# A change to a kernel

A Trainium2 kernel in raw Bass. Each change is traced through the code before it is run; then its result is given, and at the end why.

## The inputs

From the reference program:

~~~python
D_MODEL = 1024
BATCH = 1
SEQ = 256
DEPTH = 2
GRID_W = 64
D_MIX = D_MODEL
GROUP_W = D_MIX // 4
HEAD_DIM = 64
CONV_A_WIDTH = 31
GQA_HEADS = GROUP_W // HEAD_DIM
GQA_KV_HEADS = 2
CHUNK = 128
SGU_GROUPS = GROUP_W // HEAD_DIM
SGU_GROUP_DIM = GROUP_W // SGU_GROUPS
MLA_HEADS = GROUP_W // HEAD_DIM
MLA_Q_LORA = 3 * D_MODEL // 16
MLA_KV_LORA = D_MODEL // 8
MLA_NOPE = 64
MLA_ROPE = 32
MLA_V = GROUP_W // MLA_HEADS
Q_BLOCK = 128
ROPE_THETA = 10000.0
D_FF = 2816
FFN_CONV_WIDTH = 3
DEEPNORM_ALPHA = (2 * DEPTH) ** 0.25
DEEPNORM_BETA = (8 * DEPTH) ** -0.25
LN_EPS = 1e-5
RMS_EPS = 1e-6
SPLIT_SIZES = (2 * GROUP_W,
               GQA_HEADS * HEAD_DIM,
               GQA_KV_HEADS * HEAD_DIM,
               GQA_KV_HEADS * HEAD_DIM,
               2 * GROUP_W,
               MLA_Q_LORA,
               MLA_KV_LORA,
               MLA_ROPE)
D_IN_PROJ = sum(SPLIT_SIZES)
FFN_RESIDUAL = 0.5
SSD_HEADS = 16
SSD_HEAD_DIM = 64
SSD_GROUPS = 2
BLOCK = 128
def setup_inputs(seed=0):
    out = dict(first_inputs(seed))
    for name, value in second_inputs(seed + 1).items():
        if name != "x":
            out[name + "_2"] = value
    return out
def setup_inputs(seed=0):
    import zlib
    import numpy as np
    out = dict(_drawn_inputs(seed))
    spreads = {}
    factors = {'conv_a_b': 6.826,
     'ln_a_g': 8.0,
     'ln_a_b': 8.0,
     'qk_norm_q': 8.0,
     'qk_norm_k': 8.0,
     'sgu_ln_g': 8.0,
     'sgu_ln_b': 8.0,
     'sgu_b': 8.0,
     'mla_q_norm': 8.0,
     'mla_kv_norm': 8.0,
     'ffn_conv_b': 5.047,
     'mem_norm_2': 7.318,
     'mem_knorm_2': 8.0,
     'ssd_conv_b_2': 3.876,
     'attn_bqkv_2': 4.558,
     'attn_qnorm_2': 7.924,
     'attn_knorm_2': 8.0,
     'attn_sinks_2': 117.503,
     'attn_bo_2': 4.145,
     'xattn_norm_2': 8.0,
     'xattn_qnorm_2': 8.0}
    for name, (base, spread) in spreads.items():
        noise = np.random.default_rng([zlib.crc32(name.encode()), seed]).standard_normal(out[name].shape)
        drawn = base * np.exp(spread * noise) if base else spread * noise
        out[name] = __import__('jax').numpy.asarray(drawn.astype(out[name].dtype))
    for name, factor in factors.items():
        out[name] = (out[name] * factor).astype(out[name].dtype)
    return out
~~~

## The kernel

This version passes the check below. Parts that the changes do not touch are left out, as marked.

~~~python
from contextlib import ExitStack
import numpy as np
import concourse.bass as bass
from concourse import mybir
ALU = mybir.AluOpType
ACT = mybir.ActivationFunctionType
F32 = mybir.dt.float32
F32R = mybir.dt.float32r
AX_X = mybir.AxisListType.X
P = 128
T = 256
TT = T // P
D = 1024
KT = D // P
# ... lines 15 to 18 left out
UNIT = 2048
RING = 3
# ... lines 21 to 26 left out
MEM_HEADS = 4
# ... lines 28 to 43 left out
def constants():
    cols, total = constant_columns()
# ... lines 46 to 91 left out
    at, w = cols["mla_rot"]
# ... lines 93 to 103 left out
    pick = np.zeros((16, 16, P))
    for h in range(16):
        pick[h, h] = 1.0
# ... lines 107 to 119 stand in the diff
        groups.append([(f"ffn_conv_w{l}a", 88)])
        groups.append([(f"ffn_conv_w{l}b", 44), (f"ffn_conv_b{l}", 44)])
    where = {}
    for g, rows in enumerate(groups):
# ... lines 124 to 128 left out
    return len(groups), where
RAW_UNITS = {"mla0": "m0.mv", "mla1": "m1.mv", "pool": "spo3"}
# ... lines 131 to 135 left out
def weight_units():
    units = [(f"mem{j}", 1) for j in range(8)]
# ... lines 138 to 151 left out
    for n, (name, dmas) in enumerate(units):
        landed[n % RING] += 16 * dmas
        raw = name in RAW_UNITS
# ... lines 155 to 160 left out
    def next(self, sem, k=1):
        key = id(sem)
        self.value[key] = self.value.get(key, 0) + k
        if self.turn is None:
            return self.value[key]
        assert key in self.per, "a semaphore that the loop doesn't declare"
        return self.turn * self.per[key] + self.value[key]
# ... lines 168 to 179 left out
    def claim(self, bank, name):
        self.fills[bank] += 1
        assert name not in self.of, name
        self.of[name] = (bank, self.fills[bank])
        return self.fills[bank]
# ... lines 185 to 218 left out
def mixed_block_kernel(nc, inp, consts, mem_dram, out, upto=None):
    cols, ncols = constant_columns()
    ngroups, prow = parameter_rows()
    place = weight_units()
    names = Names()
    with ExitStack() as ctx:
        def sb(name, shape, dt=F32):
            return ctx.enter_context(nc.sbuf_tensor(name, shape, dt))
        def sem(name):
            return ctx.enter_context(nc.semaphore(name))
        bank = [ctx.enter_context(nc.psum_tensor(f"bank{b}", [P, HALF], F32)) for b in range(8)]
        raw = sb("raw", [P, RING, UNIT])
# ... lines 231 to 240 left out
        con = sb("con", [P, cols["pick"][0]])
        par = sb("par", [P, ngroups, P])
        wide = sb("wide", [P, 2, D])
        st = sb("st", [P, 64])
        eps = sb("eps", [P, 2])
        bn = sb("bn", [P, TT, 2, 6])
        mv = sb("mv", [P, TT, 2])
        sd = sb("sd", [P, TT])
# ... lines 249 to 256 left out
        work = sb("work", [P, WORK])
        top = {}
# ... lines 259 to 328 left out
        x_raw = carve("xat", KT, T)
        x_sq = carve("xat", KT, T)
        x_sd = carve("xat", 4, T, at=0)
        x_q = x_raw
# ... lines 333 to 338 stand in the diff
        def cst(name):
            a, w = cols[name]
            return con[:, a:a + w]
        def par_col(name, i=0):
            g, at, _ = prow[name]
            return par[:, g, at + i:at + i + 1]
# ... lines 345 to 349 left out
        mem_ready = sem("mem_ready")
        mem_out = sem("mem_out")
        mem_in = sem("mem_in")
# ... lines 353 to 359 stand in the diff
        x_in = sem("x_in")
        memx_in = sem("memx_in")
        wide_in = sem("wide_in")
# ... lines 363 to 365 left out
        z_ready = sem("z_ready")
        sd_ready = sem("sd_ready")
        var_ready = sem("var_ready")
# ... lines 369 to 376 left out
        norm_ready = sem("norm_ready")
# ... lines 378 to 397 left out
        vec_step = sem("vec_step")
# ... lines 399 to 401 left out
        RESIDUAL = {("mix_norm_2", l): (f"ffn1.{l}", 0.5) for l in range(2)}
        RESIDUAL |= {("xattn_norm_2", 0): ("ssd.out", 1.0), ("xattn_norm_2", 1): ("swa.out", 1.0)}
        RESIDUAL |= {("ffn2_norm_2", l): (f"xo{l}", 1.0) for l in range(2)}
# ... lines 405 to 414 stand in the diff
                    src = inp["ffn_conv_w"][int(name[-2])].rearrange("k (j p) -> (k j) p", p=P)
                    src = src[0:88] if name[-1] == "a" else src[88:132]
                elif name.startswith("ffn_conv_b"):
                    src = inp["ffn_conv_b"][int(name[-1])].rearrange("(j p) -> j p", p=P)
                elif name == "ssd_conv_w_2":
                    src = inp[key][0].rearrange("k (j p) -> (k j) p", p=P)
                elif name in ("qk_norm_q", "qk_norm_k", "attn_qnorm_2", "attn_knorm_2"):
                    for e in range(2):
                        loads.append((stage[at:at + n, g, 64 * e:64 * e + 64], inp[key]))
                    continue
                elif name == "mla_q_norm":
                    for l in range(2):
                        loads.append((stage[at + 2 * l:at + 2 * l + 1, g, :], inp[key][l:l + 1, 0:P]))
                        loads.append((stage[at + 2 * l + 1:at + 2 * l + 2, g, 0:64], inp[key][l:l + 1, P:192]))
                    continue
                elif name == "attn_bqkv_2":
                    src = inp[key][0, 0:1280].rearrange("(j p) -> j p", p=P)
                elif len(inp[key].shape) == 1:
                    src = inp[key].rearrange("(j p) -> j p", p=P)
                else:
# ... lines 435 to 441 stand in the diff
            SMALL_AT[phase] = at
        split_order = [name for name in place if place[name][3] is not None]
        def split_waits(q):
            n, slot, value, _ = place[split_order[q]]
# ... lines 446 to 471 left out
        def _(pe):
            seen = Count()
            mm = pe.matmul
            def claim(b, name):
                n = names.claim(b, name)
                if n >= 2:
                    pe.wait_ge(bank_drained[b], n - 1)
                return bank[b]
            def taken(name):
                b, n = names.of[name]
                pe.wait_ge(bank_drained[b], n)
# ... lines 483 to 487 left out
            def raw_weights(name):
                _, slot, value, _ = place[name]
# ... lines 490 to 519 left out
            def pair_fm(unit, b, name):
                w = weights(unit, (KT, 256))
                dst = claim(b, name)
                first = First()
# ... lines 524 to 526 left out
            def pair_tm(unit, b, name):
                w = weights(unit, (KT, 256))
                dst = claim(b, name)
                first = First()
# ... lines 531 to 533 left out
            def turn(src, tag):
                for b in range(4):
                    claim(b, f"{tag}.t{b}")
                for tt in range(TT):
                    pe.wait_ge(z_ready, seen.next(z_ready))
# ... lines 539 to 547 left out
            def out_rows(units, tag, bias=None):
# ... lines 549 to 556 left out
                for u, unit in enumerate(units):
                    pe.wait_ge(act_split, seen.next(act_split))
                    w = weights(unit, (2, D))
                    first = First()
                    end = u == len(units) - 1
                    for tt in range(TT):
                        for r in range(2):
                            for h in range(2):
                                b = 4 + 2 * tt + h
                                for p, (s, v) in enumerate(PASSES):
                                    ins = first(mm(bank[b][:, :], act[s][:, u % 2, r, P * tt:P * tt + P],
                                                   w[v][:, r, HALF * h:HALF * h + HALF],
                                                   start=u == 0 and r == 0 and p == 0 and bias is None,
                                                   stop=end and r == 1 and p == 2))
# ... lines 571 to 597 stand in the diff
                claim(b, f"{tag}.ms{h}")
                for c in range(2):
                    ins = mm(bank[b][:, 0:T], cst("mean256"), sq[:, 2 * h + c, :], start=c == 0, stop=c == 1)
                ins.then_inc(bank_full[b], 1)
# ... lines 602 to 604 left out
            def ffn_any(tag, prev):
                turned(prev)
                have = seen.next(act_split, 0)
                unit_names = [n for n, _ in ffn_units(tag)]
# ... lines 609 to 612 left out
                def up_pair(k, b, turns):
                    w = split_unit(k, turns, KT)
                    first = First()
# ... lines 616 to 626 left out
                def down(k, c, turns, last=False):
                    pe.wait_ge(act_split, have + c + 1 if turns is None else turns * 2 + have + c + 1)
                    w = split_unit(k, turns, 2)
                    first = First()
# ... lines 631 to 658 left out
            def attention(heads, tag, prob=prob):
# ... lines 660 to 668 left out
                def transposes(h, d):
# ... lines 670 to 672 left out
                    for s in range(TT):
                        for t in range(TT):
                            if P * s >= d["keys"][t]:
                                continue
                            dst = T * s + P * t - (P if s and d["keys"][0] < T else 0)
# ... lines 678 to 704 left out
            def mixer(l):
# ... lines 706 to 712 left out
                first = First()
# ... lines 714 to 722 left out
                first = First()
# ... lines 724 to 736 left out
                pe.wait_ge(norm_ready, seen.next(norm_ready))
# ... lines 738 to 748 left out
                first = First()
# ... lines 750 to 812 left out
            def ssd():
# ... lines 814 to 855 left out
                first = First()
                for k in range(4):
# ... lines 858 to 860 left out
                    src = mix[:, 8 + 2 * k:10 + 2 * k, :]
# ... lines 862 to 902 left out
            def swa():
# ... lines 904 to 907 left out
                first = First()
                pe.wait_ge(small_in, SMALL_AT["swa"])
                for tt in range(TT):
                    dst = bank[2][:, 256 * tt:256 * tt + 256]
# ... lines 912 to 922 left out
                pe.wait_ge(norm_ready, seen.next(norm_ready))
# ... lines 924 to 933 left out
                pe.wait_ge(norm_ready, seen.next(norm_ready, 4))
# ... lines 935 to 939 left out
            def xattn(l):
# ... lines 941 to 946 left out
                pe.wait_ge(norm_ready, seen.next(norm_ready, 4))
# ... lines 948 to 953 left out
        def _(act):
            seen = Count()
            def step(ins):
                ins.then_inc(act_step, 1)
                act.wait_ge(act_step, seen.next(act_step))
            def full(name):
                b, n = names.of[name]
                act.wait_ge(bank_full[b], n)
                return bank[b]
            def taken(name):
                b, n = names.of[name]
                act.wait_ge(bank_drained[b], n)
            def drained(name, ins):
                ins.then_inc(bank_drained[names.of[name][0]], 1)
            def copy(dst, src):
                return act.activation(dst, src, ACT.Copy)
            split_next = [0]
            def split():
                q = split_next[0]
                split_next[0] += 1
                slot, value, begun, n = split_waits(q)
                act.wait_ge(landed[slot], value)
                if begun is not None:
                    act.wait_ge(unit_passed, begun)
                copy(w_hi[:, q % RING, 0:n], raw[:, slot, 0:n]).then_inc(hi_ready, 1)
            def split_in_loop(tag, k, turn):
# ... lines 980 to 983 left out
                copy(w_hi[:, q % RING, :], raw[:, slot, :]).then_inc(hi_ready, 1)
            def take_stream(tag, gain, bias=None):
                for b in range(4):
                    full(f"{tag}.t{b}")
                    for j in range(2):
                        k = 2 * b + j
                        ins = act.activation((xt_hi if bias is None else xt_raw)[:, k, :],
                                             bank[b][:, T * j:T * j + T], ACT.Identity,
                                             scale=gain(k), bias=0.0 if bias is None else bias(k))
                    ins.then_inc(xhi_ready, 1)
            def out_rows(units):
# ... lines 995 to 1023 stand in the diff
                    if 1 <= j <= 4:
                        b = full(f"memk{j - 1}")
                        drained(f"memk{j - 1}", copy(mem_k[:, 2 * j - 2:2 * j, :], b[:, :]))
# ... lines 1027 to 1041 stand in the diff
            def deviation(tag, h):
                b = full(f"{tag}.ms{h}")
                drained(f"{tag}.ms{h}", act.activation(x_sd[:, h, :], b[:, 0:T], ACT.Sqrt, bias=eps[:, 1:2]))
            def norm(tag, l):
                if tag in ("mix", "ffn"):
                    for tt in range(TT):
                        act.wait_ge(var_ready, seen.next(var_ready))
                        act.activation(sd[:, tt:tt + 1], mv[:, tt, 1:2], ACT.Sqrt,
                                       bias=eps[:, 0:1]).then_inc(sd_ready, 1)
                    if (tag, l) == ("ffn", 1):
                        return
                    take_stream(f"{tag}{l}", lambda k: par_col(f"ln_{tag}_g", KT * l + k),
                                lambda k: par_col(f"ln_{tag}_b", KT * l + k))
# ... lines 1055 to 1057 left out
            def rms_of_stream(tag, l):
                for tt in range(TT):
                    if (tag, l) == ("ffn1_norm_2", 0):
                        act.wait_ge(var_ready, seen.next(var_ready))
# ... lines 1062 to 1065 left out
                    act.activation(sd[:, tt:tt + 1], st[:, tt:tt + 1], ACT.Sqrt, scale=1.0 / D,
                                   bias=eps[:, 1:2]).then_inc(sd_ready, 1)
# ... lines 1068 to 1116 left out
            def attention(heads, tag, prob=prob):
                def result(h):
                    d = heads[h]
                    if d["last"]:
                        g = sum(e["last"] for e in heads[:h])
                        b = full(f"{tag}.o{g}")
                        if len(d["v"]) == 2:
                            drained(f"{tag}.o{g}", copy(mix[:, d["tile"]:d["tile"] + 2, :], b[:, :]))
                        else:
                            drained(f"{tag}.o{g}", copy(mix[:, d["tile"], :], b[:, 0:T]))
                for h, d in enumerate(heads):
                    act.wait_ge(max_ready, seen.next(max_ready))
                    b = full(f"{tag}.s{h}")
                    for t in range(TT):
                        at, n = d["at"][t], d["keys"][t]
                        src = b if d["slope"] is None else prob[:, h % prob.shape[1], :]
# ... lines 1133 to 1137 left out
                    else:
                        act.activation(sinkexp[:, h % 2, :], nmax[:, h % 2, :], ACT.Exp,
                                       bias=w_sink[:, 0, h:h + 1]).then_inc(exp_ready, 1)
# ... lines 1141 to 1147 left out
            def turned_probs(h, heads, tag):
                b = full(f"{tag}.p{h}")
                n = sum(heads[h]["keys"])
                drained(f"{tag}.p{h}", copy(prob_t[:, h % 2, 0:n], b[:, 0:n]))
            def mixer(l):
# ... lines 1153 to 1160 left out
                drained(f"{t}.q", copy(g_raw[:, 0:2, :], b[:, :]))
# ... lines 1162 to 1164 left out
                drained(f"{t}.kv", copy(g_v[:, :, :], b[:, T:2 * T]))
# ... lines 1166 to 1177 left out
                drained(f"{t}.cq", copy(m_c[0:64, 1, :], b[0:64, T:2 * T]))
# ... lines 1179 to 1181 left out
                drained(f"{t}.ckv", copy(m_kr[64:96, :], b[64:96, T:2 * T]))
                b = full(f"{t}.qms")
                drained(f"{t}.qms", act.activation(g_sd[:, 0:2, :], b[:, :], ACT.Sqrt, bias=eps[:, 1:2]))
                b = full(f"{t}.kms")
                drained(f"{t}.kms", act.activation(g_sd[:, 2, :], b[:, 0:T], ACT.Sqrt, bias=eps[:, 1:2]))
# ... lines 1187 to 1193 left out
                drained(f"{t}.cms", act.activation(m_sd[:, 1, :], b[:, T:2 * T], ACT.Sqrt, scale=1.0 / 128,
                                                   bias=eps[:, 1:2]))
                act.wait_ge(var_ready, seen.next(var_ready))
                act.activation(sd[:, 0:TT], mv[:, :, 1], ACT.Sqrt, bias=eps[:, 0:1]).then_inc(sd_ready, 1)
# ... lines 1198 to 1212 left out
                for j in range(2):
                    ins = act.activation(mix[:, j, :], a_acc[:, j, :], ACT.Silu, scale=par_col("ln_a_g", 2 * l + j),
                                         bias=par_col("ln_a_b", 2 * l + j))
# ... lines 1216 to 1219 left out
            def ssd():
# ... lines 1221 to 1244 left out
                for k in range(4):
# ... lines 1246 to 1253 left out
                    drained(f"sp{k}", ins)
                for tt in range(TT):
                    for h in range(2):
                        b = full(f"sxt{tt}{h}")
                        drained(f"sxt{tt}{h}", copy(s_xtok[:, tt, HALF * h:HALF * h + HALF], b[:, :]))
                b = full("sbt")
                drained("sbt", copy(s_btok[:, :, :], b[:, 0:2 * P]))
# ... lines 1261 to 1269 left out
                for g in range(2):
                    b = full(f"sst{g}")
                    drained(f"sst{g}", copy(s_state[:, g, :], b[:, :]))
# ... lines 1273 to 1275 left out
                for tt in range(TT):
# ... lines 1277 to 1283 left out
                    act.activation(st[:, 16 + 2 * tt:18 + 2 * tt], st[:, 8 + 2 * tt:10 + 2 * tt], ACT.Sqrt,
                                   scale=1.0 / HALF, bias=eps[:, 1:2]).then_inc(sd_ready, 1)
# ... lines 1286 to 1296 left out
            def swa():
                def projected(j):
                    b = full(f"w{j}")
                    for e in range(2):
                        k = 2 * j + e
                        ins = act.activation(w_raw[:, k, :], b[:, T * e:T * e + T], ACT.Identity,
                                             bias=par_col("attn_bqkv_2", k))
# ... lines 1304 to 1307 left out
                def deviation_of(j):
                    b = full(f"wms{j}")
                    drained(f"wms{j}", act.activation(w_sq[:, 2 * j:2 * j + 2, :], b[:, :], ACT.Sqrt,
                                                      bias=eps[:, 1:2]))
# ... lines 1312 to 1316 left out
                drained("wv", copy(w_v[:, :, :], b[:, :]))
# ... lines 1318 to 1320 left out
                for kt in range(2):
                    b = full(f"wk{kt}")
                    drained(f"wk{kt}", copy(w_k[:, 2 * kt:2 * kt + 2, :], b[:, :]))
# ... lines 1324 to 1331 left out
            def xattn(l):
                split()
                for j in range(5):
                    if j < 3:
                        split()
                    if j < 4:
                        b = full(f"xq{l}.{j}")
                        drained(f"xq{l}.{j}", copy(x_raw[:, 2 * j:2 * j + 2, :], b[:, :]))
# ... lines 1340 to 1348 left out
        def _(dve):
            seen = Count()
            def step(ins):
                ins.then_inc(vec_step, 1)
                dve.wait_ge(vec_step, seen.next(vec_step))
            def full(name):
                b, n = names.of[name]
                dve.wait_ge(bank_full[b], n)
                return bank[b]
            def taken(name):
                b, n = names.of[name]
                dve.wait_ge(bank_drained[b], n)
            def drained(name, ins):
                ins.then_inc(bank_drained[names.of[name][0]], 1)
            def stt(out, in0, scalar, in1, op0, op1):
                return dve.scalar_tensor_tensor(out=out, in0=in0, scalar=scalar, in1=in1, op0=op0, op1=op1)
# ... lines 1365 to 1367 left out
                return ap.unsqueeze(1).broadcast_to([ap.shape[0], n, ap.shape[1]])
            def over(ap, n):
                return ap.unsqueeze(2).broadcast_to([ap.shape[0], ap.shape[1], n])
# ... lines 1371 to 1376 stand in the diff
                slot, _, _, n = split_waits(q)
                dve.wait_ge(hi_ready, q + 1)
                tt_(w_lo[:, q % RING, 0:n], raw[:, slot, 0:n], w_hi[:, q % RING, 0:n].bitcast(F32),
                    ALU.subtract).then_inc(unit_split, 1)
            def split_in_loop(tag, k, turn):
# ... lines 1382 to 1384 left out
                tt_(w_lo[:, q % RING, :], raw[:, slot, :], w_hi[:, q % RING, :].bitcast(F32),
                    ALU.subtract).then_inc(unit_split, 1)
            def split_operand(side, src):
                step(dve.tensor_copy(act_hi[:, side, :, :], src))
                tt_(act_lo[:, side, :, :], src, act_hi[:, side, :, :].bitcast(F32),
                    ALU.subtract).then_inc(act_split, 1)
            def out_rows(units, written):
                def pair(u):
                    written[u]()
                    if u >= 2:
                        dve.wait_ge(unit_passed, place[units[u - 2]][0] + 2)
# ... lines 1396 to 1405 stand in the diff
                    if biased:
                        part = slice(2 * b, 2 * b + 2)
                        step(dve.tensor_copy(xt_hi[:, part, :], xt_raw[:, part, :]))
                        ins = tt_(xt_lo[:, part, :], xt_raw[:, part, :], xt_hi[:, part, :].bitcast(F32), ALU.subtract)
                    else:
                        for j in range(2):
                            k = 2 * b + j
                            ins = stt(xt_lo[:, k, :], bank[b][:, T * j:T * j + T], gain(k),
                                      xt_hi[:, k, :].bitcast(F32), ALU.mult, ALU.subtract)
                    drained(f"{tag}.t{b}", ins)
            def stats(tt, src):
                for h in range(2):
                    ins = dve.bn_stats(bn[:, tt, h, :], src[:, HALF * h:HALF * h + HALF])
                step(ins)
                dve.bn_aggr(mv[:, tt, :], bn[:, tt, :, :]).then_inc(var_ready, 1)
            def center_scale(tt, dst, src):
# ... lines 1422 to 1437 stand in the diff
                dve.memset(eps[:, 1:2], RMS_EPS)
                dve.memset(a_pad[:, :, :], 0.0)
                dve.memset(zero[:, :], 0.0).then_inc(ready, 1)
                for tt in range(TT):
                    dve.wait_ge(sd_ready, seen.next(sd_ready))
# ... lines 1443 to 1462 stand in the diff
                    b = full(f"{name}.{tt}{h}")
                    part = x[:, tt, HALF * h:HALF * h + HALF]
                    if factor is None:
                        ins = stt(part, part, ALPHA, b[:, :], ALU.mult, ALU.add)
                    else:
                        ins = stt(part, b[:, :], factor, part, ALU.mult, ALU.add)
                    drained(f"{name}.{tt}{h}", ins)
            def norm(tag, l):
                if tag in ("mix", "ffn"):
                    dve.wait_ge(x_done, seen.next(x_done))
                    for tt in range(TT):
# ... lines 1474 to 1476 left out
                        stats(tt, x[:, tt, :])
                    if (tag, l) == ("ffn", 1):
                        dve.wait_ge(wide_in, 32 * 5)
                        for tt in range(TT):
                            step(center_scale(tt, z[:, tt, :], x[:, tt, :]))
                            step(tt_(z[:, tt, :], z[:, tt, :], wide[:, 0, :], ALU.mult))
                            tt_(x[:, tt, :], z[:, tt, :], wide[:, 1, :], ALU.add).then_inc(wide_used, 1)
                        dve.wait_ge(wide_used, 4 + TT)
# ... lines 1485 to 1490 stand in the diff
                    dve.memset(st[:, 32:33], 0.0).then_inc(var_ready, 1)
                    dve.memset(st[:, 33:34], 0.0).then_inc(var_ready, 1)
                else:
                    for tt in range(TT):
                        residual(tag, l, tt)
                for tt in range(TT):
                    dve.wait_ge(sd_ready, seen.next(sd_ready))
# ... lines 1498 to 1508 stand in the diff
                    b, n = names.of[f"{tag}.g{c}"]
                    dve.wait_ge(bank_drained[b], n if turn is None else turn + n)
                    b, n = names.of[f"{tag}.u{c}"]
# ... lines 1512 to 1527 left out
            def convffn(l):
# ... lines 1529 to 1531 left out
                def taps(c, name, dst, tile0, turn):
                    dve.wait_ge(center_ready, seen.next(center_ready))
                    b, n = names.of[name]
                    for g, side in ((wa, 0), (wb, 1)):
                        for j in range(2):
# ... lines 1537 to 1539 left out
                            src = bank[b][:, T * j:T * j + T - 1] if side == 0 else bank[b][:, T * j + 1:T * j + T]
# ... lines 1541 to 1605 left out
            def mixer(l):
# ... lines 1607 to 1615 left out
                for j in range(2):
                    dve.tensor_scalar(a_acc[:, j, :], a_pad[:, j, 0:T], par[:, g, j:j + 1],
                                      par_col("conv_a_b", 2 * l + j), ALU.mult, ALU.add).then_inc(vec_step, 1)
                done = seen.next(vec_step, 2)
                for tap0 in range(1, TAPS_A, 6):
                    with dve.Fori(0, 3, 1) as i:
                        for k in range(2):
                            for j in range(2):
                                dve.wait_ge(vec_step, i * 4 + done - 1 + 2 * k + j)
# ... lines 1625 to 1627 left out
                    done = seen.next(vec_step, 12)
                    split()
                dve.wait_ge(vec_step, done)
# ... lines 1631 to 1635 left out
                stt(g_raw[:, 2, :], g_raw[:, 2, :], par_col("qk_norm_k", l), g_sd[:, 2, :],
                    ALU.mult, ALU.mult).then_inc(norm_ready, 1)
                dve.wait_ge(norm_ready, seen.next(norm_ready))
# ... lines 1639 to 1644 left out
                ins.then_inc(var_ready, 1)
# ... lines 1646 to 1652 left out
                dve.wait_ge(sd_ready, seen.next(sd_ready))
# ... lines 1654 to 1695 left out
            def ssd():
# ... lines 1697 to 1717 left out
                stt(s[1], s[0], -1.0, s[0], ALU.mult, ALU.min).then_inc(dt_step, 1)
# ... lines 1719 to 1792 left out
                for tt in range(TT):
                    dve.wait_ge(sd_ready, seen.next(sd_ready))
# ... lines 1795 to 1799 left out
                    ins.then_inc(z_ready, 1)
# ... lines 1801 to 1810 left out
            def swa():
# ... lines 1812 to 1816 left out
                for j in (4, 0, 1, 2, 3):
# ... lines 1818 to 1820 left out
                    step(dve.reciprocal(w_sq[:, 2 * j:2 * j + 2, :], w_sq[:, 2 * j:2 * j + 2, :]))
                    gain = par_col("attn_qnorm_2" if j < 4 else "attn_knorm_2")
                    stt(w_q[:, 2 * j:2 * j + 2, :], w_raw[:, 2 * j:2 * j + 2, :], gain, w_sq[:, 2 * j:2 * j + 2, :],
                        ALU.mult, ALU.mult).then_inc(norm_ready, 1)
                seen.next(norm_ready, 5)
                attention(attention_heads("swa", dict(q=w_q, k=w_k, v=w_v, tile=0)), "w", w_prob)
                def outputs(u):
                    return lambda: [taken(f"w.o{2 * u + j}") for j in range(2)]
                out_rows([f"swaout{j}" for j in range(4)], [outputs(u) for u in range(4)])
# ... lines 1830 to 1836 stand in the diff
                         [lambda u=u: taken(f"x{l}.o{u}") for u in range(4)])
            def store():
                for tt in range(TT):
# ... lines 1840 to 1843 left out
        def _(pool):
            seen = Count()
            def step(ins):
                ins.then_inc(pool_step, 1)
                pool.wait_ge(pool_step, seen.next(pool_step))
            def full(name):
                b, n = names.of[name]
                pool.wait_ge(bank_full[b], n)
            def load_wide(gain, bias):
                for i, src in enumerate((gain, bias)):
                    pool.dma_start(wide[:, i, :], src.partition_broadcast(P)).then_inc(wide_in, 16)
                seen.next(wide_in, 32)
            def apply_wide(next_load):
                pool.wait_ge(wide_in, seen.next(wide_in, 0))
                for tt in range(TT):
                    pool.wait_ge(z_ready, seen.next(z_ready))
# ... lines 1860 to 1867 left out
            def start():
                load_wide(inp["ln_in_g"], inp["ln_in_b"])
                seen.next(z_ready, TT)
                pool.wait_ge(mem_ready, 4)
# ... lines 1872 to 1905 left out
            def ssd():
# ... lines 1907 to 1912 left out
                for k, w in enumerate(POOL_WINDOWS):
                    b, n = names.of[f"sp{k}"]
                    pool.wait_ge(bank_drained[b], n)
                    src, bufs, shift = p_u, (p_a, p_b), 1
                    while shift < w:
                        dst = bufs[0]
                        step(pool.tensor_tensor(out=dst[:, :, POOL_PAD:], in0=src[:, :, POOL_PAD:],
                                                in1=src[:, :, POOL_PAD - shift:POOL_PAD + T - shift], op=ALU.add))
                        src, bufs, shift = dst, bufs[::-1], 2 * shift
# ... lines 1922 to 1939 left out
            def swa():
                full("w4")
                pool.dma_start(w_bias[0:1, 0:D], inp["attn_bo_2"][0:1, :]).then_inc(small_in, 16)
                pool.dma_start(w_bias[0:1, D:D + 256], inp["attn_bqkv_2"][0:1, 1280:1536]).then_inc(small_in, 16)
# ... lines 1944 to 1954 left out
        def _(sp):
# ... lines 1956 to 1962 left out
            def turn_for(name):
                n = place[name][0]
                if n >= RING:
                    before = order[n - RING]
                    if before in RAW_UNITS:
                        b, k = names.of[RAW_UNITS[before]]
                        sp.wait_ge(bank_full[b], k)
                    else:
                        sp.wait_ge(unit_split, place[before][3] + 1)
                return landed[place[name][1]]
            def columns(name, w, c0, n):
                s = turn_for(name)
                sp.dma_start(slot(name, n), source(w, c0, n)).then_inc(s, 16)
            def rows(name, w, r0, nr=2):
                s = turn_for(name)
# ... lines 1978 to 1989 stand in the diff
                    columns(f"in{l}.{j}", w, 256 * j, 256)
                columns(f"in{l}.6", w, 1536, 256)
                columns(f"in{l}.7", w, 1728, 160)
                name = f"mla{l}"
                s, k = turn_for(name), place[name][1]
                sp.dma_start(raw[:, k, 0:384], inp["mla_w_uq"][l, 0:P, :]).then_inc(s, 16)
                sp.dma_start(raw[0:64, k, 384:768], inp["mla_w_uq"][l, P:192, :]).then_inc(s, 16)
                sp.dma_start(raw[:, k, 768:1280], inp["mla_w_ukv"][l]).then_inc(s, 16)
                sp.dma_start(raw[:, k, 1280:1792].rearrange("p (g q) -> p g q", g=4),
# ... lines 1999 to 2001 left out
            def stream_ffn(tag, w_up, w_down):
                up = w_up.rearrange("(k p) n -> p k n", p=P)
                down = w_down.rearrange("(r p) n -> p r n", p=P)
                _, s0, _, q0 = place[f"{tag}.gate0"]
                columns(f"{tag}.gate0", w_up, 0, 256)
                columns(f"{tag}.up0", w_up, DFF, 256)
                def load(k, i, dst_rows, src):
                    s = (s0 + k) % RING
                    sp.wait_ge(unit_split, q0 + k - RING + 1 if i is None else i * 6 + q0 + k - RING + 1)
                    sp.dma_start(raw[:, s, :].rearrange("p (a b) -> p a b", a=dst_rows), src).then_inc(landed[s], 16)
# ... lines 2012 to 2044 left out
            def store():
                columns("spare", inp["mem_wkv_2"], 0, 256)
                for tt in range(TT):
                    for h in range(2):
                        b, n = names.of[f"ffn2.1.{tt}{h}"]
                        sp.wait_ge(bank_drained[b], n)
                    sp.dma_start(out[0, P * tt:P * tt + P, :], x[:, tt, :]).then_inc(stored, 16)
                sp.wait_ge(stored, 16 * TT)
# ... lines 2053 to 2063 left out
def build(nc, arrays, upto=None):
    inp = {n: nc.dram_tensor(f"in_{n}", arrays[f"in_{n}"].shape, F32, kind="ExternalInput").ap() for n in INPUTS}
    consts = nc.dram_tensor("in_constants", arrays["in_constants"].shape, F32, kind="ExternalInput").ap()
# ... lines 2067 to 2078 left out
~~~

## The check

Each version is built for the chip and then run in the instruction-level simulator with its race detector on. The run must end, and the outputs must be finite and agree with the reference within bounds. A version can fail by a data race, a semaphore race, a deadlock, NaN or inf, wrong values, a read of memory that it has not written, or a refusal by the build. The simulator fills memory that was never written with NaN and refuses most reads of bytes that still belong to an earlier tile.

## Change 1, to the kernel above

~~~diff
--- before.py
+++ after.py
@@ -107,13 +107,11 @@
     put("pick", pick.reshape(16, 2048))
     return c
 def parameter_rows():
-    groups = [[("ln_in_g", 8), ("ln_in_b", 8), ("mem_norm_2", 8), ("mem_knorm_2", 2), ("xattn_qnorm_2", 4),
-               ("mla_kv_norm", 2), ("mla_q_norm", 4), ("qk_norm_q", 2), ("qk_norm_k", 2),
-               ("attn_qnorm_2", 1), ("attn_knorm_2", 1), ("attn_bqkv_2", 10),
-               ("ln_a_g", 4), ("ln_a_b", 4), ("conv_a_b", 4), ("ssd_norm_2", 8), ("pool_scale_2", 8)]]
-    for l in range(2):
-        groups.append([(f"conv_a_w{l}", 62)])
-    groups.append([("ln_mix_g", 16), ("ln_mix_b", 16), ("ln_ffn_g", 16), ("ln_ffn_b", 16)])
+    groups = [[("ln_in_g", 8), ("ln_in_b", 8), ("mem_norm_2", 8), ("mem_knorm_2", 2)]]
+    groups.append([("conv_a_w0", 62), ("xattn_qnorm_2", 4), ("mla_kv_norm", 2), ("mla_q_norm", 4), ("qk_norm_q", 2),
+                   ("qk_norm_k", 2), ("attn_qnorm_2", 1), ("attn_knorm_2", 1), ("attn_bqkv_2", 10),
+                   ("ln_a_g", 4), ("ln_a_b", 4), ("conv_a_b", 4), ("ssd_norm_2", 8), ("pool_scale_2", 8)])
+    groups.append([("conv_a_w1", 62), ("ln_mix_g", 16), ("ln_mix_b", 16), ("ln_ffn_g", 16), ("ln_ffn_b", 16)])
     groups.append([("ffn1_norm_2", 16), ("mix_norm_2", 16), ("xattn_norm_2", 16), ("ffn2_norm_2", 16),
                    ("ssd_conv_b_2", 12), ("ssd_conv_w_2", 48)])
     for l in range(2):
@@ -333,6 +331,7 @@
         mem_k = carve("mem", KT, T, at=WORK - 4096)
         mem_v = carve("mem", TT, D, at=WORK - 2048)
         assert max(top["swa"], top["xat"]) <= WORK - 4096
+        top["start"] = 4 * T
         stage = carve("start", ngroups, P)
         memx = carve("start", TT, D)
         ident = con[:, cols["ident"][0]:cols["ident"][0] + P]
@@ -353,7 +352,9 @@
         unit_passed = sem("unit_passed")
         bank_full = [sem(f"bank_full{b}") for b in range(8)]
         bank_drained = [sem(f"bank_drained{b}") for b in range(8)]
+        ident_in = sem("ident_in")
         const_in = sem("const_in")
+        early_in = sem("early_in")
         stage_in = sem("stage_in")
         stage_clear = sem("stage_clear")
         ready = sem("ready")
@@ -405,10 +406,12 @@
         RESIDUAL |= {("ffn1_norm_2", 1): ("ffn2.0", 0.5), ("store", 0): ("ffn2.1", 0.5)}
         RESIDUAL |= {("mix", l): (f"m{l}.out", None) for l in range(2)}
         RESIDUAL |= {("ffn", l): (f"conv{l}", None) for l in range(2)}
-        def stage_loads():
+        def stage_loads(early):
             loads = []
             for name, (g, at, n) in prow.items():
                 key = name
+                if early != (g == 0):
+                    continue
                 if name.startswith("conv_a_w"):
                     src = inp["conv_a_w"][int(name[-1])].rearrange("k (j p) -> (k j) p", p=P)
                 elif name.startswith("ffn_conv_w"):
@@ -435,7 +438,7 @@
                     src = inp[key].rearrange("l (j p) -> (l j) p", p=P)
                 loads.append((stage[at:at + n, g, :], src))
             return loads
-        STAGE_DMAS = len(stage_loads())
+        EARLY_DMAS, STAGE_DMAS = len(stage_loads(True)), len(stage_loads(False))
         SMALL_AT, at = {}, 0
         for phase, n in (("m0", 3), ("m1", 3), ("ssd", 3), ("swa", 3)):
             at += 16 * n
@@ -571,27 +574,30 @@
                                 if end and r == 1:
                                     ins.then_inc(bank_full[b], 1)
             def start():
-                pe.wait_ge(const_in, 16)
+                pe.wait_ge(ident_in, 16)
                 pe.wait_ge(ready, 1)
-                pe.wait_ge(stage_in, 16 * STAGE_DMAS)
-                for g in range(ngroups):
-                    b = g // 4
-                    if g % 4 == 0:
-                        claim(b, f"par{b}")
-                    ins = pe.transpose(bank[b][:, P * (g % 4):P * (g % 4) + P], stage[:, g, :], ident)
-                    if g % 4 == 3 or g == ngroups - 1:
-                        ins.then_inc(bank_full[b], 1)
+                def turn_parameters(b, first, groups):
+                    claim(b, f"par{first}")
+                    for i, g in enumerate(groups):
+                        ins = pe.transpose(bank[b][:, P * i:P * i + P], stage[:, g, :], ident)
+                    ins.then_inc(bank_full[b], 1)
+                pe.wait_ge(early_in, 16 * EARLY_DMAS)
+                turn_parameters(0, 0, range(1))
                 turn(memx, "mem")
                 turned("mem")
                 for j in range(4):
                     pair_fm(f"mem{j}", j % 2, f"memk{j}")
                 for j in range(4):
                     pair_tm(f"mem{4 + j}", 2 + j % 2, f"memv{j}")
-                wide_norm("mem", mem_k, x_sq)
+                    if j == 0:
+                        pe.wait_ge(const_in, 16)
+                    if j < 3:
+                        mean_squares("mem", x_sq, j)
+                pe.wait_ge(stage_in, 16 * STAGE_DMAS)
+                turn_parameters(0, 1, range(1, 5))
+                turn_parameters(1, 5, range(5, ngroups))
+                mean_squares("mem", x_sq, 3)
                 turn(z, "x0")
-            def wide_norm(tag, raw, sq):
-                for h in range(4):
-                    mean_squares(tag, sq, h)
             def mean_squares(tag, sq, h):
                 pe.wait_ge(sq_ready, seen.next(sq_ready))
                 b = 4 + h % 2
@@ -995,29 +1001,25 @@
                 for _ in range(units):
                     split()
             def start():
-                act.dma_start(con[:, :], consts[:, 0:cols["pick"][0]]).then_inc(const_in, 16)
+                act.dma_start(con[:, 0:P], consts[:, 0:P]).then_inc(ident_in, 16)
                 act.wait_ge(stage_clear, 1)
-                for dst, src in stage_loads():
-                    act.dma_start(dst, src).then_inc(stage_in, 16)
+                for dst, src in stage_loads(True):
+                    act.dma_start(dst, src).then_inc(early_in, 16)
                 act.wait_ge(ready, 1)
                 act.wait_ge(memx_in, 16)
+                act.dma_start(con[:, P:], consts[:, P:cols["pick"][0]]).then_inc(const_in, 16)
                 for tt in range(TT):
                     step(act.activation(z[:, tt, :], memx[:, tt, :], ACT.Square, accum_out=st[:, tt:tt + 1]))
                     act.activation(st[:, 2 + tt:3 + tt], st[:, tt:tt + 1], ACT.Sqrt, scale=1.0 / D,
                                    bias=eps[:, 1:2]).then_inc(sd_ready, 1)
-                for _ in range(2):
-                    split()
-                for b in range(3):
-                    full(f"par{b}")
-                    n = min(4, ngroups - 4 * b)
-                    drained(f"par{b}", copy(par[:, 4 * b:4 * b + n, :], bank[b][:, 0:P * n]))
-                for b in range(3):
-                    taken(f"par{b}")
+                def take_parameters(first, n):
+                    b = full(f"par{first}")
+                    drained(f"par{first}", copy(par[:, first:first + n, :], b[:, 0:P * n]))
+                    taken(f"par{first}")
+                take_parameters(0, 1)
+                split()
                 take_stream("mem", lambda k: par_col("mem_norm_2", k))
-                for tt in range(TT):
-                    act.wait_ge(var_ready, seen.next(var_ready))
-                    act.activation(sd[:, tt:tt + 1], mv[:, tt, 1:2], ACT.Sqrt,
-                                   bias=eps[:, 0:1]).then_inc(sd_ready, 1)
+                split()
                 for j in range(9):
                     if j < 8:
                         split()
@@ -1027,15 +1029,20 @@
                     elif j > 4:
                         b = full(f"memv{j - 5}")
                         drained(f"memv{j - 5}", copy(mem_v[:, :, 256 * (j - 5):256 * (j - 5) + 256], b[:, :]))
-                wide_norm("mem", mem_k)
+                    if j == 3:
+                        for tt in range(TT):
+                            act.wait_ge(var_ready, seen.next(var_ready))
+                            act.activation(sd[:, tt:tt + 1], mv[:, tt, 1:2], ACT.Sqrt,
+                                           bias=eps[:, 0:1]).then_inc(sd_ready, 1)
+                    if 4 <= j < 8:
+                        taken(f"memk{j - 4}")
+                        squares(mem_k, j - 4)
+                    if 5 <= j < 8:
+                        deviation("mem", j - 5)
+                take_parameters(1, 4)
+                take_parameters(5, ngroups - 5)
+                deviation("mem", 3)
                 take_stream("x0", lambda k: par_col("ln_in_g", k), lambda k: par_col("ln_in_b", k))
-            def wide_norm(tag, raw):
-                for h in range(4):
-                    if tag == "mem":
-                        taken(f"memk{h}")
-                    squares(raw, h)
-                for h in range(4):
-                    deviation(tag, h)
             def squares(raw, h):
                 act.activation(x_sq[:, 2 * h:2 * h + 2, :], raw[:, 2 * h:2 * h + 2, :],
                                ACT.Square).then_inc(sq_ready, 1)
@@ -1371,6 +1378,7 @@
             def two(ap):
                 return ap.rearrange("p (a b) -> p a b", a=2)
             split_next = [0]
+            split_late = []
             def split():
                 q = split_next[0]
                 split_next[0] += 1
@@ -1396,10 +1404,11 @@
                     split_operand(u % 2, mix[:, 2 * u:2 * u + 2, :])
                 pair(0)
                 pair(1)
-                for u in range(len(units)):
+                for u in range(len(units) - 1):
                     split()
                     if u + 2 < len(units):
                         pair(u + 2)
+                split_late.append(True)
             def take_stream(tag, gain, biased=False):
                 for b in range(4):
                     dve.wait_ge(xhi_ready, seen.next(xhi_ready))
@@ -1422,16 +1431,13 @@
                 dve.wait_ge(sd_ready, seen.next(sd_ready))
                 step(dve.reciprocal(rs[:, tt:tt + 1], sd[:, tt:tt + 1]))
                 return dve.tensor_scalar(dst, src, mv[:, tt, 0:1], rs[:, tt:tt + 1], ALU.subtract, ALU.mult)
-            def wide_norm(tag, raw, dst, gain):
-                for h in range(4):
-                    if tag != "mem" and h < 2:
-                        split()
-                    taken(f"{tag}.ms{h}")
-                    step(dve.reciprocal(x_sd[:, h, :], x_sd[:, h, :]))
-                    for c in range(2):
-                        k = 2 * h + c
-                        ins = stt(dst[:, k, :], raw[:, k, :], gain(c), x_sd[:, h, :], ALU.mult, ALU.mult)
-                    ins.then_inc(mem_ready if tag == "mem" else norm_ready, 1)
+            def head_norm(tag, h, raw, dst, gain, done):
+                taken(f"{tag}.ms{h}")
+                step(dve.reciprocal(x_sd[:, h, :], x_sd[:, h, :]))
+                for c in range(2):
+                    k = 2 * h + c
+                    ins = stt(dst[:, k, :], raw[:, k, :], gain(c), x_sd[:, h, :], ALU.mult, ALU.mult)
+                ins.then_inc(done, 1)
             def start():
                 dve.memset(stage[:, :, :], 0.0).then_inc(stage_clear, 1)
                 dve.memset(eps[:, 0:1], LN_EPS)
@@ -1443,20 +1449,27 @@
                     step(dve.reciprocal(rs[:, tt:tt + 1], st[:, 2 + tt:3 + tt]))
                     dve.tensor_scalar(memx[:, tt, :], memx[:, tt, :], rs[:, tt:tt + 1], None,
                                       ALU.mult).then_inc(z_ready, 1)
-                for tt in range(TT):
-                    dve.wait_ge(x_in, 16 * TT)
-                    stats(tt, x[:, tt, :])
-                for _ in range(2):
+                taken("par0")
+                split()
+                take_stream("mem", lambda k: par_col("mem_norm_2", k))
+                split()
+                for j in range(8):
                     split()
-                for b in range(3):
-                    taken(f"par{b}")
-                take_stream("mem", lambda k: par_col("mem_norm_2", k))
-                for tt in range(TT):
-                    center_scale(tt, z[:, tt, :], x[:, tt, :]).then_inc(z_ready, 1)
-                for _ in range(8):
-                    split()
-                wide_norm("mem", mem_k, mem_k, lambda c: par_col("mem_knorm_2", c))
+                    if j == 2:
+                        for tt in range(TT):
+                            dve.wait_ge(x_in, 16 * TT)
+                            stats(tt, x[:, tt, :])
+                    if j == 3:
+                        for tt in range(TT):
+                            center_scale(tt, z[:, tt, :], x[:, tt, :]).then_inc(z_ready, 1)
+                    if j >= 5:
+                        memory_key(j - 5)
                 take_stream("x0", None, biased=True)
+                memory_key(3)
+                taken("par1")
+                taken("par5")
+            def memory_key(h):
+                head_norm("mem", h, mem_k, mem_k, lambda c: par_col("mem_knorm_2", c), mem_ready)
             def residual(tag, l, tt):
                 name, factor = RESIDUAL[tag, l]
                 for h in range(2):
@@ -1485,6 +1498,8 @@
                         return
                     for tt in range(TT):
                         center_scale(tt, z[:, tt, :], x[:, tt, :]).then_inc(z_ready, 1)
+                    split_late.pop()
+                    split()
                     take_stream(f"{tag}{l}", None, biased=True)
                     return
                 if (tag, l) == ("ffn1_norm_2", 0):
@@ -1498,11 +1513,13 @@
                     step(dve.reciprocal(rs[:, tt:tt + 1], sd[:, tt:tt + 1]))
                     dve.tensor_scalar(z[:, tt, :], x[:, tt, :], rs[:, tt:tt + 1], None,
                                       ALU.mult).then_inc(z_ready, 1)
+                split_late.pop()
+                split()
                 take_stream(f"{tag}{l}", lambda k: par_col(tag, KT * l + k))
             def after_ffn(tag):
                 split_next[0] += 6 * TURNS
                 if split_next[0] < len(split_order):
-                    split()
+                    split_late.append(True)
             def ffn(kind, l):
                 tag = f"{kind}.{l}"
                 def chunk(c, turn):
@@ -1830,7 +1847,10 @@
             def xattn(l):
                 split()
                 split()
-                wide_norm(f"xn{l}", x_raw, x_q, lambda c: par_col("xattn_qnorm_2", 2 * l + c))
+                for h in range(MEM_HEADS):
+                    if h < 2:
+                        split()
+                    head_norm(f"xn{l}", h, x_raw, x_q, lambda c: par_col("xattn_qnorm_2", 2 * l + c), norm_ready)
                 seen.next(norm_ready, 4)
                 attention(attention_heads("mem", dict(q=x_q, k=mem_k, v=mem_v)), f"x{l}")
                 out_rows([f"xo{l}.{j}" for j in range(4)],
@@ -1978,12 +1998,19 @@
                 sp.dma_start(raw[:, place[name][1], 0:nr * w.shape[1]].rearrange("p (r n) -> p r n", r=nr),
                              w[r0:r0 + nr * P, :].rearrange("(r p) n -> p r n", p=P)).then_inc(s, 16)
             def start():
-                for tt in range(TT):
-                    if tt == 0:
-                        sp.dma_start(memx[:, :, :], inp["mem_2"][0].rearrange("(t p) d -> p t d", p=P)).then_inc(memx_in, 16)
-                    sp.dma_start(x[:, tt, :], inp["x"][0, P * tt:P * tt + P, :]).then_inc(x_in, 16)
+                sp.dma_start(memx[:, :, :], inp["mem_2"][0].rearrange("(t p) d -> p t d", p=P)).then_inc(memx_in, 16)
+                late, sent = stage_loads(False), 0
                 for j in range(8):
                     columns(f"mem{j}", inp["mem_wkv_2"], 256 * j, 256)
+                    if j == 2:
+                        for tt in range(TT):
+                            sp.dma_start(x[:, tt, :], inp["x"][0, P * tt:P * tt + P, :]).then_inc(x_in, 16)
+                        sp.wait_ge(stage_clear, 1)
+                    if j >= 2:
+                        upto_row = STAGE_DMAS * (j - 1) // 6
+                        for dst, src in late[sent:upto_row]:
+                            sp.dma_start(dst, src).then_inc(stage_in, 16)
+                        sent = upto_row
             def mixer(l):
                 w = inp["w_in"][l]
                 for j in range(6):
~~~

### Trace

1. The diff, in order.
 - `parameter_rows`: nine groups become eight. Group 0 keeps four names, and the small rows join `conv_a_w0` and the ln rows join `conv_a_w1`.
 - `top["start"] = 4 * T`: moves `stage` and `memx` in `work`.
 - New semaphores `ident_in` and `early_in`.
 - `stage_loads(early)` is split by group.
 - PE `start`: `par0` on bank 0, mean squares placed between the memv pairs, then `par1`/`par5` on banks 0/1.
 - ACT `start`: a two-part `con` load and interleaved squares, deviations and parameter copies.
 - DVE: `split_late`, one split deferred out of `out_rows`/`after_ffn` into the norms, `head_norm`, and a new order in `start`.
 - SP `start`: x and the late stage rows are issued among the mem units.

2. Rows per group. Group 1 is 62+4+2+4+2+2+1+1+10+4+4+4+8+8 = 116. Group 2 is 62+64 = 126. Group 3 is 64+12+48 = 124. The others are 88. All fit 128. The conv reads `par[:, g, j:j + 1]`, which needs the taps at row 0; `conv_a_w{l}` is still first in its group. `range(1, 5)` fills 512 columns, exactly one bank, and `range(5, 8)` fills 384. ACT copies `par[:, 1:5]` and `par[:, 5:8]`, the same sizes.

3. Space in `work`. `stage` is 8*128 = 1024 elements, at 1024..2048 if `carve` starts from `top`; `memx` is at 2048..4096. `x_sd` at 0..1024 is written by ACT while `stage` is still waiting for the late transposes. Do they overlap? They meet at 1024 and do not. `x_sd` and `x_raw` live together in xattn, so `x_raw` must begin at 1024 or later and `x_sq` at 3072 or later, clear of `stage`. `x_sq` can cover half of `memx`. The first squares come at ACT j=4, after `full("memk3")`, and that matmul follows every `memx` transpose on PE, which completes matmuls in order. ACT's own `memx` reads are stepped. `carve` itself is left out.

4. Constants. `con[:, 0:P]` must hold the identity. `cols["ident"][0]` is not printed; the rest of the diff is consistent with 0. The remainder arrives under `const_in`, awaited by PE before the first `mean256` use. DVE reaches later `con` reads through `ms0`, hence after it. Pool passes `mem_ready` 4, after it too.

5. Stage rows. ACT sends group 0 after `stage_clear` and PE waits `16 * EARLY_DMAS`. SP waits `stage_clear`, then sends late rows up to S*1//6, S*2//6, ..., S*6//6 = S at j=7, so every row is sent. Each semaphore is awaited at its full total, so partial DMA counts cannot satisfy it. The unnamed rows of each group were zeroed by the memset.

6. Can the start deadlock? SP's mem3 waits for the q0 split. ACT reaches q0 after `take_parameters(0, 1)`, which needs only ACT's own DMAs, the memset and PE.
 - ACT j=0 splits q2. j=1 splits q3 (unit 0 passed) and drains memk0. j=2 does q4, memk1. j=3 does q5, memk2, then waits for `var_ready`.
 - DVE emits that at its j=2, after q4 and `x_in`; SP issued the x loads after mem2, before mem3. DVE j=3 splits q5, whose hi part ACT already made, then waits `sd_ready`. No cycle.
 - ACT j=4: q6, memk3, squares 0. j=5: q7 (memv0 passed), memv0 drained, squares 1, deviation 0. PE's ms0 needs only squares 0.
 - j=6: q8 needs memv1, which follows ms0. Squares 2, deviation 1. j=7: q9 needs memv2, after ms1. Squares 3, deviation 2; ms2 claims bank 4, freed by deviation 0.
 - j=8 drains memv3. Then par1 and par5 find banks 0 and 1 drained of memk2 and memk3; ms3 finds bank 5 drained by deviation 1. All proceed.

7. DVE in the same stretch: `memory_key(0..2)` at j=5..7 waits for deviations 0..2, which ACT makes in its trips 5..7 with q7..q9 ahead of them. The in-place writes of `mem_k` follow the squares that read them through `sq_ready`, the ms matmul and the deviation. The gain row `mem_knorm_2` is in group 0, covered by `taken("par0")`.

8. Bank counts. Bank 0 fills are par0=1, mem.t0=2, memk0=3, memk2=4, par1=5, x0.t0=6. DVE's `taken("par1")` waits for 5 after it has itself drained fill 6, so it passes. Each fill is claimed only after the previous drain, so increments are ordered across engines. Bank 1 is alike with par5. ACT waits its own par copies before later gains; the x0 gains are in group 0 anyway.

9. `memory_key(3)` now follows the x0 stream on DVE. PE may begin the first two next units (q8, q9 already split) once x0 is drained, and ACT may empty them while DVE still reads `x_sd[:, 3, :]` and writes `mem_k`. Does that output land in `x_sd` or `mem_k`? The first ACT lines of `mixer` and the carve of its buffers are left out, as is the waiter on `mem_out`. Units from q10 on need a DVE split, issued after `memory_key(3)`, so only this short window is exposed. It remains open, with no printed overlap. Pool's DRAM copy waits `mem_ready` 4, so it cannot start early.

10. `split_late`. In `out_rows` of four units, splits u=0,1,2 remain; pairs 2 and 3 are still made at u=0,1. Which unit is deferred? Start makes ten splits for eight mem units, two ahead. In xattn the four splits before `out_rows` bring xq2, xq3, xo0, xo1; then xo2, xo3, next0 stay and next1 moves. PE needs next1 only after the stream, and the split precedes `take_stream`. The ACT hi copy waits for the slot of unit n-3 = xo2, already split. No cycle.

11. Appends against pops. Out of mixer, ssd, swa and xattn: popped in mix, xattn and ffn2 norms. After conv0: popped in norm ffn 0. After conv1: norm ("ffn", 1) returns early, and `ffn1_norm_2`, 0 pops instead. After the last ffn the length guard suppresses the append and store pops nothing. The deferred write of `w_lo` is guarded as before: `hi_ready` follows ACT's wait on `unit_passed`. The ring cannot overwrite its raw slot, since SP waits `unit_split` for it.

12. Removed helpers. `wide_norm` goes on three engines; DVE's xattn is rewritten with the same split order and `norm_ready` increments. PE and ACT xattn bodies are partly unprinted; `mean_squares`, `squares` and `deviation` exist separately for them.

13. Weighing: counts, banks, ring order and stage lifetime all close. The riskiest access is the late `memory_key(3)` read of `x_sd` against the mixer's first ACT output, which no printed line closes; the riskiest one that does close is `x_sd` beside the live `stage`, closed by `top["start"] = 4 * T`. The forecast is a pass, with a data race as the main alternative.

Verdict before the run: it passes the check (chance of passing: 79 in 100).

### Result

The version passed the check.

## Why change 1 passed

A near version failed with a data race:

~~~text
RaceCondition: Single-core race (core 0)
READ(work) without proper synchronization with prior op WRITE(work) which is DVE instruction #36, but this READ is only synchronized with DVE instructions through #35.
Prior Instruction I-9180 : DVE Reciprocal wait:S[bank_drained4]>=1 out=[dt.float32@work_set:[[15104, 128], [1, 256]]] in=[dt.float32@work_set:[[15104, 128], [1, 256]]]  update:S[vec_step]++1
[cut]
~~~

From that version to this one:

~~~diff
--- before.py
+++ after.py
@@ -332,4 +332,5 @@
         mem_v = carve("mem", TT, D, at=WORK - 2048)
         assert max(top["swa"], top["xat"]) <= WORK - 4096
+        top["start"] = 4 * T
         stage = carve("start", ngroups, P)
         memx = carve("start", TT, D)
~~~

The weak point is early reuse of `work`. For heads 0 to 2, PE now issues `mean_squares` before `turn_parameters(0, 1, range(1, 5))` and `turn_parameters(1, 5, range(5, ngroups))`, and the matching `deviation` and `memory_key` do not wait for those transposes, so `x_sd` is written while PE still has groups of `stage` to transpose. `x_sd = carve("xat", 4, T, at=0)` takes elements 0 to 1023. `top["start"] = 4 * T` starts `stage` (8 groups of 128) at 1024, on the reading that `carve` begins at `top`; its body is left out.

The near version differs only by that line. Its message names a DVE `Reciprocal` in `work`, 256 elements wide, in place, waiting on `bank_drained4` at 1. That fits `dve.reciprocal(x_sd[:, h, :], x_sd[:, h, :])` for head 0, since `mem.ms0` is the first fill of bank 4. Without the line these 256 elements cover groups 0 and 1 of `stage`. The read is likely PE's transpose of group 1, which waits on `stage_in` and its bank and on nothing from that reciprocal.

The deciding rule comes from the message and the code: a read must be ordered after an earlier write of the same bytes by another engine. In this version the bytes are disjoint, so no order is needed. The pass settles nothing about the chip.

The trace in hindsight. The forecast was right. Step 3 decided it: `x_sd` and `stage` "meet at 1024 and do not" overlap, and step 13 names `top["start"] = 4 * T` as the closing line. The near run confirms that pair.

Step 2 is false where it says "The others are 88": the four convolution groups are 88, but group 0 holds 8+8+8+2 = 26. All still fit 128.

Steps 3 and 4 rested on left-out lines, the body of `carve` and the value of `cols["ident"][0]`. Step 9 left open whether mixer output meets `x_sd` or `mem_k` before `memory_key(3)`; the detector reported no race there, which settles it for the check. Steps 10 to 12 rested partly on unprinted phase bodies.

To carry over. When a start phase is reordered so that scratch writes can precede the last reads of a staging buffer in the same arena, compare the two offset ranges in elements, or find a wait that holds each scratch write until those reads are done.
